# A change to a kernel

A Trainium2 kernel in Tile. Each change is traced through the code before it is run; then its result is given, and at the end why.

## The inputs

From the reference program:

~~~python
D_MODEL = 1024
BATCH = 1
SEQ = 512
DEPTH = 1
HEAD_DIM = 64
N_HEADS_A = 8
N_KV_A = 2
GROUP_A = N_HEADS_A // N_KV_A
N_HEADS_B = 8
WINDOW = 128
WIN_BLOCK = 128
T5_BUCKETS = 32
T5_MAX_DIST = 128
GRID_W = 64
NA_ROWS = 8
NA_COLS = 16
PEER_HEADS = 8
PEER_KEYS = 128
N_EXPERTS = PEER_KEYS * PEER_KEYS
PEER_QDIM = 256
PEER_HALF = PEER_QDIM // 2
PEER_TOPK = 16
PEER_CHUNK = 128
EPS = 1e-6
NEG = -1e30
W_QA = N_HEADS_A * HEAD_DIM
W_KVA = N_KV_A * HEAD_DIM
W_B = N_HEADS_B * HEAD_DIM
D_MIX = W_QA + W_B
D_IN = W_QA + 2 * W_KVA + 3 * W_B
IN_SPLITS = [W_QA, W_QA + W_KVA, W_QA + 2 * W_KVA, W_QA + 2 * W_KVA + W_B, W_QA + 2 * W_KVA + 2 * W_B]
A_Q_HEADS = 8
A_KV_HEADS = 2
A_GROUP = A_Q_HEADS // A_KV_HEADS
B_HEADS = 4
B_V_DIM = 2 * HEAD_DIM
A_Q = A_Q_HEADS * HEAD_DIM
A_KV = A_KV_HEADS * HEAD_DIM
B_QK = B_HEADS * 2 * HEAD_DIM
B_V = B_HEADS * B_V_DIM
MIX_WIDTH = A_Q + B_V
IN_WIDTH = A_Q + 2 * A_KV + 2 * B_QK + B_V
D_FF = 4 * D_MODEL
ROPE_THETA = 10000.0
def setup_inputs(seed=0):
    out = dict(first_inputs(seed))
    for name, value in second_inputs(seed + 1).items():
        if name != "x":
            out[name + "_2"] = value
    return out
def setup_inputs(seed=0):
    import zlib
    import numpy as np
    out = dict(_drawn_inputs(seed))
    spreads = {}
    factors = {'norm1_g': 4.501,
     'sink_a': 8.0,
     'out_norm_a': 4.168,
     'out_norm_b': 4.125,
     'a_q_norm_g_2': 8.0,
     'a_k_norm_g_2': 8.0,
     'b_q_norm_g_2': 5.29,
     'b_k_norm_g_2': 7.051,
     'lambda_q1_2': 5.926,
     'lambda_k1_2': 4.593,
     'lambda_q2_2': 4.564,
     'lambda_k2_2': 8.0}
    for name, (base, spread) in spreads.items():
        noise = np.random.default_rng([zlib.crc32(name.encode()), seed]).standard_normal(out[name].shape)
        drawn = base * np.exp(spread * noise) if base else spread * noise
        out[name] = __import__('jax').numpy.asarray(drawn.astype(out[name].dtype))
    for name, factor in factors.items():
        out[name] = (out[name] * factor).astype(out[name].dtype)
    return out
~~~

## The kernel

This version passes the check below. Parts that the changes do not touch are left out, as marked.

~~~python
from contextlib import ExitStack, contextmanager, nullcontext
import numpy as np
import concourse.bass as bass
import concourse.tile as tile
from concourse import mybir
F32 = mybir.dt.float32
F32R = mybir.dt.float32r
F16 = mybir.dt.float16
U32 = mybir.dt.uint32
I32 = mybir.dt.int32
AF = mybir.ActivationFunctionType
ALU = mybir.AluOpType
AX = mybir.AxisListType
PSUM = bass.MemoryType.PSUM
P = 128
T = 512
D = 1024
KD = 8
EPS = 1e-6
NEG = -1e30
ROWS, COLS = 8, 64
NCH = 128
GRP = 8
NPRE = 44
EARLY = 0
AT = 1
def _groups():
    pre, fresh = [list(range(*r, 2)) for r in ((0, NPRE), (NPRE, NCH))]
    ngrp, out = NCH // GRP, []
    for g in range(ngrp):
        n = 1 if g == 0 else (len(pre) + ngrp - g - 1) // (ngrp - g)
        pairs = [pre.pop(0) for _ in range(n)]
        pairs += [fresh.pop(0) for _ in range(GRP // 2 - n)]
        out.append([c + j for c in pairs for j in range(2)])
    assert not pre and not fresh
    return out
GROUPS = _groups()
RSQRT_SEED = float(0x5F3759DF)
BOFF = [0, 2, 5, 8, 10]
GSC = 2.0 ** 15
BAND = [(0, 2), (0, 3), (1, 4), (2, 4)]
VEC_COLS = {
    "b_ada": (0, 48), "norm1_g": (48, 8), "norm2_g": (56, 8), "final_g": (64, 8),
    "attn_norm_g_2": (72, 8), "mlp_norm_g_2": (80, 8), "out_norm_a": (88, 4),
    "out_norm_b": (92, 4), "sink_a": (96, 8), "b_subln_g_2": (104, 1),
}
NVEC = 105
def build(tc, a, out, stop=None, tap=None):
    nc = tc.nc
    PE, V, S, G = nc.tensor, nc.vector, nc.scalar, nc.gpsimd
# ... lines 51 to 53 left out
    def nm(s):
        cnt[0] += 1
        return f"{s}_{cnt[0]}"
    def taps(name, ap):
        if tap and name in tap:
            st(tap[name], ap)
    def f(ap):
        return ap.bitcast(F32)
    def bc(ap, axis, shape):
        return ap.unsqueeze(axis).broadcast_to(shape)
    with (
        tc.tile_pool(name="const", bufs=1) as cp,
        tc.tile_pool(name="act", bufs=1) as actp,
        tc.tile_pool(name="w", bufs=1) as wp,
        tc.tile_pool(name="ps", bufs=2, space=PSUM) as pp,
        tc.tile_pool(name="dr", bufs=1, space=bass.MemoryType.DRAM) as dp,
    ):
        phase = [None]
        PSB = {"mm": 2, "S": 3, "T": 2, "O": 1}
        def psum(tag="mm"):
            return pp.tile([P, T], F32, name=nm("p" + tag), tag=tag, bufs=PSB[tag])
        TB = {"sq": 2, "nt": 2, "ot": 2, "g": 2, "acc": 2}
        pools = {}
        def scoped(key, **kw):
            es = ExitStack()
            pools[key] = es.enter_context(tc.tile_pool(name=nm(key), **kw))
            return es
        def big(name="g"):
            tag = name if name in TB else "g"
            return pools["tmp"].tile([P, T], F32, name=nm(name), tag=tag, bufs=TB[tag])
        def small(name, n=4):
            return cp.tile([P, n], F32, name=nm(name), tag=f"sm{n}", bufs=4 if n == 16 else 12)
        def tmp(name, shape=(P, T), dt=F32, bufs=2):
            return phase[0].tile(list(shape), dt, name=nm(name), tag=name, bufs=bufs)
        ident = cp.tile([P, P], F32, name="ident")
        ones = cp.tile([P, P], F32, name="ones")
        vec = cp.tile([P, NVEC], F32, name="vec")
        ada = cp.tile([P, 48], F32, name="ada")
        rrs = cp.tile([P, T], F32, name="rrs")
        xt = cp.tile([P, KD, T], F32, name="xt")
        ah = actp.tile([P, KD, T], F32R, name="ah")
        al = actp.tile([P, KD, T], F32R, name="al")
        def vcol(name):
            o, n = VEC_COLS[name]
            return vec[:, o:o + n]
        def rawtile():
            return wp.tile([P, 1024], F32, name=nm("wr"), tag="wr", bufs=3)
        def wtile():
            return wp.tile([P, 1024], F32R, name=nm("w"), tag="w", bufs=6)
        def load_split(src, dst=None):
            raw = rawtile()
            hi, lo = dst or (wtile(), wtile())
            ld(raw, src)
            S.copy(hi, raw)
            G.tensor_tensor(lo, raw, f(hi), op=ALU.subtract)
            return hi, lo
        def mm3(ps, wh, wl, xh, xl, first, last):
            PE.matmul(ps, wh, xh, start=first, stop=False)
            PE.matmul(ps, wh, xl, start=False, stop=False)
            PE.matmul(ps, wl, xh, start=False, stop=last)
        firsts = []
        def start(srcs, ws=None):
            ws = ws or [load_split(s) for s in srcs]
            ps, done = [], []
            def go(order=range(KD), tail=False):
                if not ps:
                    ps.extend(psum(t) for t in ("mm", "mm", "S", "O")[:len(ws)])
                n = len(done)
                last = n + len(order) == KD
                steps = [(k, j) for k in order[:-2 if tail else None] for j in range(len(ws))]
                if tail:
                    steps += [(k, j) for j in range(len(ws)) for k in order[-2:]]
                for k, j in steps:
                    (hi, lo), c = ws[j], slice(k * P, (k + 1) * P)
                    mm3(ps[j], hi[:, c], lo[:, c], ah[:, k], al[:, k],
                        not n and k == order[0], last and k == order[-1])
                done.extend(order)
                if len(done) == KD:
                    firsts.extend(ps)
            return go
        def linear_t(src, tag="mm", queued=True):
            if firsts and queued:
                return firsts.pop(0)
            hi, lo = load_split(src)
            ps = psum(tag)
            for k in range(KD):
                c = slice(k * P, (k + 1) * P)
                mm3(ps, hi[:, c], lo[:, c], ah[:, k], al[:, k], k == 0, k == KD - 1)
            return ps
        def to_rows(ps):
            sb = big("cp")
            S.copy(sb, ps)
            pr = psum("mm")
            for t in range(4):
                PE.transpose(pr[:, t * P:(t + 1) * P], sb[:, t * P:(t + 1) * P], ident)
            return pr
        def rsqrt(y, v, scale, src=None):
            V.tensor_scalar(v, v if src is None else src, scale, EPS, op0=ALU.mult, op1=ALU.add)
            V.tensor_scalar(y.bitcast(I32), v.bitcast(I32), 1, None, op0=ALU.logical_shift_right)
            V.tensor_scalar(y.bitcast(I32), y.bitcast(I32), -1.0, RSQRT_SEED, op0=ALU.mult, op1=ALU.add)
            t = small("nr", max(8, v.shape[1]))[:, :v.shape[1]]
            for _ in range(3):
                V.scalar_tensor_tensor(t, y, -0.5, y, op0=ALU.mult, op1=ALU.mult)
                V.tensor_tensor(t, t, v, op=ALU.mult)
                V.scalar_tensor_tensor(y, t, 1.5, y, op0=ALU.add, op1=ALU.mult)
        class Sums:
            def __init__(self, n, acc=None, tile=None, scale=None, eng=G):
                self.n, self.i, self.acc = n, 0, acc or (lambda: big("acc"))
                self.tile = tile or (lambda: big("sq"))
                self.scale, self.eng = scale, eng
            def add(self, x):
                kw = {} if self.scale is None else {"scale": self.scale[:, self.i:self.i + 1]}
                if self.i == 0:
                    self.acc = self.acc()
                sq = self.acc if self.i == 0 else self.tile()
                S.activation(sq, x, AF.Square, **kw)
                self.i += 1
                if self.i == self.n:
                    self.last = sq
                elif self.i > 1:
                    self.eng.tensor_tensor(self.acc, sq, self.acc, op=ALU.add)
            def columns(self):
                parts = [self.acc] if self.n == 1 else [self.acc, self.last]
                ps = psum("T")
                for t in range(4):
                    for j, p in enumerate(parts):
                        PE.matmul(ps[:, t * P:(t + 1) * P], p[:, t * P:(t + 1) * P], ones,
                                  start=j == 0, stop=j == len(parts) - 1)
                return ps.rearrange("p (t n) -> p t n", t=4)[:, :, 0]
        def spread(y):
            dg = big("dg")
            ps = psum("T")
            for t in range(4):
                c = slice(t * P, (t + 1) * P)
                V.tensor_scalar(dg[:, c], ident, y[:, t:t + 1], None, op0=ALU.mult)
                PE.matmul(ps[:, c], ones, dg[:, c], start=True, stop=True)
            return ps
        def token_rstd(sums, dim):
            v, y = small("v"), small("y")
            rsqrt(y, v, 1.0 / dim, sums.columns())
            return y
        def rstd_of(sums, dim):
            return spread(token_rstd(sums, dim))
        def rstd(tiles, dim):
            sums = Sums(len(tiles))
            for x in tiles:
                sums.add(x)
            return rstd_of(sums, dim)
        def split_to(k, src, bias=None, pool=False):
            if bias is None:
                S.copy(ah[:, k], src)
                (G if pool else V).tensor_tensor(al[:, k], src, f(ah[:, k]), op=ALU.subtract)
            elif pool:
                S.activation(src, src, AF.Identity, bias=bias)
                S.copy(ah[:, k], src)
                G.tensor_tensor(al[:, k], src, f(ah[:, k]), op=ALU.subtract)
            else:
                S.activation(ah[:, k], src, AF.Identity, bias=bias)
                V.scalar_tensor_tensor(al[:, k], src, bias, f(ah[:, k]), op0=ALU.add, op1=ALU.subtract)
        def scaled_to_act(k, gcol):
            if k % 2:
                t = big("nt")
                S.activation(t, xt[:, k], AF.Copy, scale=gcol[:, k:k + 1])
                split_to(k, t, None, True)
            else:
                S.activation(ah[:, k], xt[:, k], AF.Copy, scale=gcol[:, k:k + 1])
                V.scalar_tensor_tensor(al[:, k], xt[:, k], gcol[:, k:k + 1], f(ah[:, k]),
                                       op0=ALU.mult, op1=ALU.subtract)
        def norm_k(k, gcol, rr, shift=None):
            t = big("nt")
            V.scalar_tensor_tensor(t, xt[:, k], gcol[:, k:k + 1], rr, op0=ALU.mult, op1=ALU.mult)
            split_to(k, t, None if shift is None else shift[:, k:k + 1], k % 2 == 1)
        def norm_to_act(gcol, rr, shift=None):
            for k in range(KD):
                norm_k(k, gcol, rr, shift)
        def unperm(ap):
            return ap.rearrange("p (c r) -> p r c", r=ROWS)
        def plain(ap):
            return ap
        def evac_q(pool, ps_rows, view, scale):
            qs = pool.tile([P, T], F32R, name=nm("qs"), tag="qs", bufs=4)
            src = view(ps_rows)
            o = lambda ap: ap.rearrange("p (r c) -> p r c", r=ROWS) if view is unperm else ap
            S.activation(o(qs[0:64]), src, AF.Copy, scale=scale)
            V.scalar_tensor_tensor(o(qs[64:128]), src, scale, o(f(qs[0:64])), op0=ALU.mult, op1=ALU.subtract)
            return qs
        def evac_k(pool, ps_rows, view, tag="ks", bufs=8):
            k1 = pool.tile([P, T], F32R, name=nm("k1"), tag=tag, bufs=bufs)
            k2 = pool.tile([P, T], F32R, name=nm("k2"), tag=tag, bufs=bufs)
            src = view(ps_rows)
            o = lambda ap: ap.rearrange("p (r c) -> p r c", r=ROWS) if view is unperm else ap
            S.copy(o(k1[0:64]), src)
            V.tensor_tensor(o(k1[64:128]), src, o(f(k1[0:64])), op=ALU.subtract)
            S.copy(k2[64:128], f(k1[0:64]))
            V.tensor_copy(k2[0:64], f(k1[64:128]))
            return k1, k2
        def split_v(vst, ps):
            src = ps.rearrange("p (t h d) -> p t h d", t=4, d=64)
            S.copy(vst[:, :, :, 0], src)
            V.tensor_tensor(vst[:, :, :, 1], src, f(vst[:, :, :, 0]), op=ALU.subtract)
        def diag(col):
            d = phase[0].tile([P, P], F32, name=nm("diag"), tag="diag", bufs=4)
            G.tensor_tensor(d, ident, col.broadcast_to([P, P]), op=ALU.mult)
            return d
        def pv_out(po, dst, perm):
            t = big("ot")[0:64]
            S.copy(t, po[64:128])
            i0, i1 = po[0:64], t
            if perm:
                i0 = i0.rearrange("p (r c) -> p r c", r=ROWS)
                i1 = i1.rearrange("p (r c) -> p r c", r=ROWS)
                dst = unperm(dst)
            V.tensor_tensor(dst, i0, i1, op=ALU.add)
        def residual(src, xsrc, gate=None, acc=None, r=None, each=None):
            for n in range(KD):
                x = big("xr")
                ld(x, xsrc[:, n])
                ps = linear_t(src[n])
                if gate is None:
                    V.scalar_tensor_tensor(x, x, vcol("final_g")[:, n:n + 1], r, op0=ALU.mult, op1=ALU.mult)
                    V.tensor_tensor(xt[:, n], ps, x, op=ALU.add)
                else:
                    ins = V.scalar_tensor_tensor(xt[:, n], ps, gate[:, n:n + 1], x, op0=ALU.mult, op1=ALU.add)
                if acc is not None:
                    acc.add(xt[:, n])
                if each is not None:
                    with tc.issue_after(ins.ins):
                        each(n)
        V.memset(ones, 1.0)
        st(ident, a["ident"])
        st(vec, a["vecs"])
        shift1, scale1, gate1 = ada[:, 0:8], ada[:, 8:16], ada[:, 16:24]
        shift2, scale2, gate2 = ada[:, 24:32], ada[:, 32:40], ada[:, 40:48]
        def ada_unit(jt, raw, silu, pool=False):
            ld(raw, a["w_ada"][jt])
            if pool:
                G.tensor_tensor(raw, raw, silu, op=ALU.mult)
                S.activation(raw, raw, AF.Copy, accum_out=ada[:, jt:jt + 1])
            else:
                V.tensor_tensor_reduce(raw, raw, silu, scale=1.0, scalar=0.0, op0=ALU.mult, op1=ALU.add,
                                       accum_out=ada[:, jt:jt + 1])
        def ada_bias(cols):
            V.tensor_tensor(ada[:, cols], ada[:, cols], vcol("b_ada")[:, cols], op=ALU.add)
        tmp_scope = scoped("tmp", bufs=2)
        with tc.tile_pool(name="b1", bufs=1) as bp:
            phase[0] = bp
            ca = bp.tile([P, D], F32, name="ca")
            ld(ca, a["c"])
            S.activation(ca, ca, AF.Silu)
            cd = dp.tile([P, D], F32, name="cd")
            st(cd, ca)
            pt = [[bp.tile([P, 2, 3, 256], F32R, name=f"pt{i}{j}") for j in "hl"] for i in range(2)]
            vsb = bp.tile([P, 4, 8, 2, 64], F32R, name="vsb")
            def spare(n):
                return bp.tile([P, 10 * P], F32, name=nm("ar"), tag=("s", "bb")[n % 2], bufs=2)[:, :D]
# ... lines 309 to 316 left out
            gm = cp.tile([P, 8], F32, name="gm1")
            ws = []
            for k in range(KD):
                for j in range(2):
                    ada_unit(k + 8 * j, spare(j), ca, j == 0 and k % 2 == 1)
                if k < 4:
                    ws.append(load_split(w1[(4, 5, 0, 1)[k]], (wv[:, :1024], wv[:, 1024:2048]) if k == 3 else None))
                ada_bias(slice(k, k + 9, 8))
                V.scalar_tensor_tensor(gm[:, k:k + 1], scale1[:, k:k + 1], 1.0, vcol("norm1_g")[:, k:k + 1],
                                       op0=ALU.add, op1=ALU.mult)
                norm_k(k, gm, rr, shift1)
# ... lines 328 to 336 left out
            def soft(qs, kk, bias, sink):
                mx, den, rd = small("mx"), small("den"), small("rd")
                pss = [psum("S") for _ in range(3)]
                st_ = bp.tile([P, 10 * P], F32, name=nm("s"), tag="s", bufs=2)
# ... lines 341 to 395 left out
            vsa = bp.tile([P, 4, 2, 2, 64], F32R, name="vsa")
            split_v(vsa, vtp)
            def proj_a(i):
                qps = linear_t(w1[i])
                qss = [evac_q(bp, qps[64 * j:64 * j + 64], unperm, 0.125) for j in range(2)]
                return [(0, i, j, qss[j], ks[(2 * i + j) // 4]) for j in range(2)]
            def proj_b(i):
                vtp = to_rows(linear_t(w1[14 + i]))
                split_v(vsb[:, :, 2 * i:2 * i + 2], vtp)
                qps = linear_t(w1[6 + i])
                qss = [evac_q(bp, qps[64 * j:64 * j + 64], plain, 0.125) for j in range(2)]
                kps = linear_t(w1[10 + i])
                kss = [evac_k(bp, kps[64 * j:64 * j + 64], plain) for j in range(2)]
                return [(1, i, j, qss[j], kss[j]) for j in range(2)]
            def front(hd):
                kind, i, j, qs, kk = hd
                h = 2 * i + j
                if kind == 0:
                    bt = bp.tile([P, 3 * P], F32, name=nm("ba"), tag="ba", bufs=2)
                    ld(bt, a["bias_a"][h])
                    return soft(qs, kk, lambda qt: bt[:, (BAND[qt][0] - qt + 1) * P:(BAND[qt][1] - qt + 1) * P],
                                vcol("sink_a")[:, h:h + 1])
                bt = bp.tile([P, 10 * P], F32, name=nm("bb"), tag="bb", bufs=2)
                ld(bt, a["bias_b"][h])
                return soft(qs, kk, lambda qt: bt[:, BOFF[qt] * P:BOFF[qt + 1] * P], None)
            def back(hd, sm):
                kind, i, j, _, _ = hd
                h = 2 * i + j
                vst = (lambda kt: vsb[:, kt, h]) if kind else (lambda kt: vsa[:, kt, h // 4])
                mix(sm, vst, pt[h % 2], o[64 * j:64 * j + 64, 4 * kind + i], kind == 0)
                if j == 1:
                    (acc_a, acc_b)[kind].add(o[:, 4 * kind + i])
                if j == 1:
                    ada_unit(16 + i + 4 * kind, rawtile(), ca)
            def out_norm(acc, g0, gn):
                rr = rstd_of(acc, 512)
                for k in range(4):
                    t = big("nt")
                    V.scalar_tensor_tensor(t, o[:, g0 + k], vcol(gn)[:, k:k + 1], rr, op0=ALU.mult, op1=ALU.mult)
                    split_to(g0 + k, t, None, k % 2 == 1)
# ... lines 436 to 461 left out
            def ada_pair(n):
                for j in range(2):
                    ada_unit(24 + 2 * n + j, spare(j), ca)
# ... lines 465 to 470 left out
        gm = cp.tile([P, 8], F32, name="gm2")
        V.scalar_tensor_tensor(gm, scale2, 1.0, vcol("norm2_g"), op0=ALU.add, op1=ALU.mult)
        go = start([a["w_query"][n] for n in range(3)])
# ... lines 474 to 476 left out
        gd = dp.tile([16, P, NCH * 32], F32, name="gd")
        zd = dp.tile([NPRE, P, T], F32, name="zd")
        z_scope = scoped("z", bufs=1)
        def ztile():
            return pools["z"].tile([P, T], F32, name=nm("z"), tag="z", bufs=3)
        def sumtile():
            return pools["x"].tile([P, T], F32, name=nm("s"), tag="s", bufs=3)
        def xtile():
            return pools["x"].tile([P, 1024], F32R, name=nm("wx"), tag="wx", bufs=5)
        tmats = {}
        def fast_scopes():
            t_scope, x_scope = scoped("t", bufs=1), scoped("x", bufs=1)
            for n in "hl":
                tmats[n] = pools["t"].tile([P, 4, 4, 256], F32R, name=nm("t" + n), tag="t" + n)
            return t_scope, x_scope
        def t_operands(k):
            th, tl = tmats["h"], tmats["l"]
            b1, b2 = sumtile(), sumtile()
            t4 = f(xtile()).rearrange("p (i t) -> p i t", i=4)
            V.tensor_tensor(b1, f(ah[:, k]), f(al[:, k]), op=ALU.add)
            V.tensor_tensor(b2, f(ah[:, k + 4]), f(al[:, k + 4]), op=ALU.add)
            V.tensor_tensor(t4[:, 0], b1[:, 256:], b1[:, :256], op=ALU.subtract)
            V.tensor_tensor(t4[:, 1], b2[:, 256:], t4[:, 0], op=ALU.subtract)
            V.tensor_tensor(t4[:, 2], b2[:, 256:], b1[:, 256:], op=ALU.subtract)
            V.tensor_tensor(t4[:, 3], t4[:, 1], b2[:, :256], op=ALU.subtract)
            S.copy(th[:, k], t4)
            V.tensor_tensor(tl[:, k], t4, f(th[:, k]), op=ALU.subtract)
        def fast_pair(src, c, act, out):
# ... lines 505 to 513 left out
            def product(a, b, ps, w, eng=G):
                wv = w.rearrange("p (i a b) -> p i a b", i=2, a=2)
                hi, lo = wv[:, 0], wv[:, 1]
                S.copy(hi, a)
                eng.tensor_tensor(lo, a, f(hi), op=ALU.subtract)
                for k in range(4):
                    wh, wl = w[:, k * P:(k + 1) * P], w[:, 512 + k * P:512 + (k + 1) * P]
                    PE.matmul(ps, wh, b[0][:, k], start=k == 0, stop=False)
                    PE.matmul(ps, wh, b[1][:, k], start=False, stop=False)
                    PE.matmul(ps, wl, b[0][:, k], start=False, stop=k == 3)
# ... lines 524 to 530 left out
            q = pools["z"].tile([P, 3, 256], F32, name=nm("q"), tag="q", bufs=1)
            u2 = pools["z"].tile([P, 256], F32, name=nm("u2"), tag="u2", bufs=1)
# ... lines 533 to 552 left out
        def plain_z(c, tag="mm"):
            z = ztile()
            S.activation(z, linear_t(a["u"][c], tag, False), AF.Gelu_apprx_tanh)
            return z
        def pre():
            for c in range(NPRE):
                st(zd[c], plain_z(c))
                yield
        pre = pre()
        with tc.tile_pool(name="tk", bufs=1) as kp:
            ee = [kp.tile([P, 4, 8, 16], F32, name=f"ee{i}") for i in range(3)]
            iot = kp.tile([P, P, 2], F16, name="iot")
# ... lines 565 to 567 left out
            io16 = kp.tile([P, 8, 2], F16, name="io16")
            V.tensor_copy(io16, iot[:, 0:16, 0].rearrange("p (a j) -> p a j", j=2))
            SH = (P, 2, 4, 16)
            HK = (P, 8, 16)
            def flat(ap):
                return ap.rearrange("p h t k -> p (h t) k")
            def stage2(pr):
# ... lines 575 to 635 left out
            with tc.tile_pool(name="qy", bufs=1) as yp:
                phase[0] = yp
                vv = yp.tile([P, 2, 8, 4, 16], F32, name="vv")
                ii = yp.tile([P, 2, 8, 4, 16], U32, name="ii")
                def sub_keys():
                    skh, skl = [], []
                    for g in range(2):
                        raw = rawtile()
                        hi = yp.tile([P, 8, P], F32R, name=f"skh{g}")
                        lo = yp.tile([P, 8, P], F32R, name=f"skl{g}")
# ... lines 646 to 653 left out
                for hh in range(16):
# ... lines 655 to 658 left out
                    ytile = lambda n, shape=(P, T), dt=F32, bufs=2: yp.tile(list(shape), dt, name=nm(n), tag=n, bufs=bufs)
# ... lines 660 to 669 left out
                    sc = ytile("sc", (P, 4, P))
# ... lines 671 to 688 left out
            with tc.tile_pool(name="gg", bufs=2) as gp:
                phase[0] = gp
                silu = gp.tile([P, D], F32, name="silu", bufs=1)
                ld(silu, cd)
                for tt in range(4):
# ... lines 694 to 701 left out
                    for sub in range(4):
                        gev = gp.tile([P, P, 32], F32, name=nm("gev"), tag="gev")
                        for q in range(2):
                            t0 = sub * 32 + q * 16
                            sh = [P, 8, P, 2]
                            lt, rh, rl = (gp.tile(sh, F16, name=nm(n), tag=n) for n in ("lt", "rh", "rl"))
# ... lines 708 to 725 left out
                        if sub % 2:
                            ada_unit(40 + 2 * tt + sub // 2, gp.tile([P, D], F32, name=nm("ar"), tag="ar"), silu)
# ... lines 728 to 731 left out
        if stop == "tk":
            with tc.tile_pool(name="dbg", bufs=2) as bp:
                for b in range(16):
                    g = bp.tile([P, NCH * 32], F32, name=nm("g"), tag="g")
# ... lines 736 to 741 left out
        def pinned():
            with tc.issue_after(pin[0].ins) if pin[0] is not None else nullcontext():
                yield
        def second_raw():
            return pools["x"].tile([P, 1024], F32, name=nm("xr"), tag="xr", bufs=2)
        def v_operands(m, b11, b21, pinned=pinned):
# ... lines 748 to 752 left out
            with pinned():
# ... lines 754 to 756 left out
                V.tensor_tensor(t4[:, 3], b2[:, :256], t4[:, 1], op=ALU.subtract)
                S.copy(th, t4)
                ins = V.tensor_tensor(tl, t4, f(th), op=ALU.subtract)
            if pinned is not nullcontext:
                pin[0] = ins
        def fast_prep(n, na, src):
# ... lines 763 to 765 left out
            ld(r1, src[n + 1])
            part = lambda t, s_: t.rearrange("p (m s d) -> p m s d", s=2, d=P)[:, :nf, s_]
            a11, a12, a21, a22 = part(r0, 0), part(r0, 1), part(r1, 0), part(r1, 1)
            sums = []
# ... lines 770 to 779 left out
            def parted(src, w):
                n = src.shape[1]
                S.copy(w[:, :n], src)
                G.tensor_tensor(w[:, n:2 * n], src, f(w[:, :n]), op=ALU.subtract)
                return w, n
# ... lines 785 to 791 left out
        def fast_down(n, ats, gate, w0, w1, sums):
            nf, na = len(vmats), len(ats)
            def raw(ws, i):
                w, n = ws[i >= 2 * nf]
                return [w[:, j * n + (i % (2 * nf)) * P:][:, :P] for j in range(2)]
            swt = lambda w, i, m: [w[:, T * j + (i * nf + m) * P:][:, :P] for j in range(2)]
            lft, rgt = slice(0, 256), slice(256, 512)
            act = lambda i, c: [t[:, c] for t in ats[i]]
            tmat = lambda i, m: [t[:, i - 1] for t in vmats[m]]
            def product(ps, w, x, plain=None, half=None):
                rest = range(2 * nf, na) if plain else ()
                for i in rest:
                    mm3(ps, *raw(plain, i), *act(i, half), i == 2 * nf, w is None and i == na - 1)
                for m in range(nf if w else 0):
                    mm3(ps, *w(m), *x(m), not rest and m == 0, m == nf - 1)
            p16 = psum("T")
            product(p16[:, lft], lambda m: raw(w0, 2 * m), lambda m: act(2 * m, lft))
            p23 = psum("S")
            product(p23[:, lft], lambda m: raw(w0, 2 * m + 1), lambda m: act(2 * m + 1, lft), w0, lft)
            product(p23[:, rgt], lambda m: swt(sums[1], 1, m), lambda m: act(2 * m + 1, rgt), w0, rgt)
            product(p16[:, rgt], lambda m: swt(sums[0], 1, m), lambda m: tmat(2, m))
            q = pools["z"].tile([P, 3, 256], F32, name=nm("q"), tag="q", bufs=1)
            u2 = pools["z"].tile([P, 256], F32, name=nm("u2"), tag="u2", bufs=1)
            S.copy(q[:, 0], p16[:, lft])
            V.tensor_tensor(u2, q[:, 0], p16[:, rgt], op=ALU.add)
            p57 = psum("S")
            product(p57[:, lft], lambda m: swt(sums[0], 0, m), lambda m: tmat(1, m))
            product(p57[:, rgt], lambda m: swt(sums[1], 0, m), lambda m: tmat(3, m))
            pin[0] = V.tensor_tensor(q[:, 1:3], p57.rearrange("p (i t) -> p i t", i=2), bc(u2, 1, [P, 2, 256]), op=ALU.add)
            z0 = q[:, 0:2].rearrange("p i t -> p (i t)")
            V.tensor_tensor(z0, z0, p23, op=ALU.add)
            p4 = psum("T")
            product(p4[:, lft], lambda m: raw(w1, 2 * m + 1), lambda m: tmat(4, m), w1, lft)
            product(p4[:, rgt], None, None, w1, rgt)
            z1 = ztile()
# ... lines 827 to 831 left out
        def add_out(n, ps, gate):
            if gate is None:
                V.tensor_tensor(xt[:, n], ps, xt[:, n], op=ALU.add)
            else:
                V.scalar_tensor_tensor(xt[:, n], ps, gate[:, n:n + 1], xt[:, n], op0=ALU.mult, op1=ALU.add)
        def down(ats, src, gate, done=None):
            na = len(ats)
            half = 3 * na // 4
            def run(ps, w, cs):
                for c in cs:
                    q = slice(c * P, (c + 1) * P)
                    mm3(ps, w[0][:, q], w[1][:, q], *ats[c], c == 0, c == na - 1)
            for n in range(KD):
                if n == 0:
# ... lines 846 to 851 left out
                    for cs in (range(half), range(half, na)):
                        for ps, w in zip(pss, ws):
                            run(ps, w, cs)
                if 2 <= n < (KD if done is None else KD - 2) and vmats:
                    if n % 2 == 0:
                        fast_down(n, ats, gate, *(prep if n == 2 else fast_prep(n, na, src)))
                else:
                    if n < 2:
                        ps = pss[n]
                    else:
                        w, ps = load_split(src[n]), psum()
                        run(ps, w, range(na))
                    add_out(n, ps, gate)
                if done is not None:
                    done(n)
        xd = dp.tile([P, KD, T], F32, name="xd")
        def final_sums(n):
            st(xd[:, n], xt[:, n])
            acc1.add(xt[:, n])
            acc2.add(xt[:, n])
        t_scope, x_scope = fast_scopes()
        def acc_tile():
            return f(xtile())[:, :T]
        acc1, acc2 = [Sums(KD, acc_tile, ztile, s, V) for s in (None, vcol("final_g"))]
        with tc.tile_pool(name="pe", bufs=1) as ep:
            phase[0] = ep
            def gate_tile():
                return second_raw().rearrange("p (b j t) -> p b j t", b=16, j=2)
            def gate_pair(c):
                gt = gate_tile()
                ld(gt.rearrange("p b e t -> p b (e t)"), gd[:, :, c * 32:(c + 2) * 32].rearrange("b p w -> p b w"))
                return gt
            def gated(z, gt, j):
                r3 = lambda ap: ap.rearrange("p (b t) -> p b t", t=32)
                V.tensor_tensor(r3(z), r3(z), gt[:, :, j], op=ALU.mult)
                xh, xl = [ep.tile([P, T], F32R, name=nm("a" + s), tag="a" + s, bufs=GRP) for s in "hl"]
                S.copy(xh, z)
                pin[0] = V.tensor_tensor(xl, z, f(xh), op=ALU.subtract)
                return xh, xl
            def early(n):
                if 1 <= n <= 4:
                    t_operands(n - 1)
            tv = ep.tile([P, 2, 4, 256], F32R, name="tv")
            for gi, chunks in enumerate(GROUPS):
# ... lines 896 to 900 left out
                for c in order:
                    gt = gate_pair(c)
                    def use(cc, z, gt=gt):
                        ats[cc] = gated(z, gt, cc % 2)
# ... lines 905 to 909 left out
                    elif gi == 0:
                        for j in range(2):
                            use(c + j, plain_z(c + j, "S"))
                    else:
                        fast_pair(a["u"], c, lambda z: S.activation(z, z, AF.Gelu_apprx_tanh), use)
                    if vmats and EARLY and c == order[AT]:
                        v_operands(0, ats[chunks[0]], ats[chunks[1]], nullcontext)
                after = early if gi == 0 else final_sums if gi == len(GROUPS) - 1 else None
                down([ats[c] for c in chunks], a["v"][gi], gate2, after)
        vmats.clear()
        pin[0] = None
        taps("x1p", xt)
        taps("ada", ada)
        if stop == "peer":
            return
        c1, c2 = acc1.columns(), acc2.columns()
        x_scope.close()
        t_scope.close()
        z_scope.close()
        TB["acc"] = 1
        tmp_scope = scoped("tmp", bufs=2)
        v1, v2, y1, y2 = small("v"), small("v"), small("y"), small("y")
        rsqrt(y1, v1, 1.0 / D, c1)
        V.tensor_tensor(v2, c2, y1, op=ALU.mult)
        V.tensor_tensor(v2, v2, y1, op=ALU.mult)
        rsqrt(y2, v2, 1.0 / D)
        y12 = small("y")
        V.tensor_tensor(y12, y1, y2, op=ALU.mult)
        r12 = spread(y12)
        g12 = cp.tile([P, 8], F32, name="g12")
        V.tensor_tensor(g12, vcol("final_g"), vcol("attn_norm_g_2"), op=ALU.mult)
        w2 = a["w_in_2"]
        go = start([w2[4], w2[5], w2[0]])
        norm_to_act(g12, r12)
        go()
        S.copy(rrs, spread(y1))
        with tc.tile_pool(name="b2", bufs=1) as bp:
            phase[0] = bp
            o = xt
            rowv = bp.tile([P, 8, 64], F32, name="rowv")
            ld(rowv, a["rowv"])
            lam = small("lam")
            gk = bp.tile([P, 64], F32, name="gk")
            V.tensor_tensor(gk, rowv[:, 2], rowv[:, 3], op=ALU.mult)
            sg = bp.tile([P, 1], F32, name="sg")
            V.tensor_scalar(sg, vcol("b_subln_g_2"), 1.0 - (0.8 - 0.6), None, op0=ALU.mult)
            PTB = 3
            VB0 = 2
            def pt_tiles():
                return [bp.tile([P, 4, 256], F32R, name=nm("pt" + s), tag="pt" + s, bufs=PTB) for s in "hl"]
            def stile():
                return bp.tile([P, T], F32, name=nm("s"), tag="s", bufs=6)
            def row_sums(ps, ss):
                row = qp.tile([P, T], F32, name=nm("row"), tag="row", bufs=3)
                S.copy(row, ps)
                sq = big("sq")
                S.activation(sq, ps, AF.Square)
                V.tensor_reduce(ss, sq.rearrange("p (g d) -> p g d", d=64), axis=AX.X, op=ALU.add)
                return row
            def normed(row, rs, tab=None, gmul=None):
                d3 = row.rearrange("p (g d) -> p g d", d=64)
                V.tensor_tensor(d3, d3, bc(rs, 2, [P, 8, 64]), op=ALU.mult)
                r4 = row.rearrange("p (t h d) -> p t h d", t=4, d=64)
                if gmul is not None:
                    V.tensor_tensor(d3, d3, bc(gmul, 1, [P, 8, 64]), op=ALU.mult)
                if tab is not None:
                    gc, gs = tab
                    rot = big("rot")
                    o4 = rot.rearrange("p (t h d) -> p t h d", t=4, d=64)
                    for b_ in range(2):
                        for s_ in range(2):
                            co, ci = 32 * b_ + 16 * s_, 32 * b_ + 16 * (1 - s_)
                            V.tensor_tensor(o4[:, :, :, co:co + 16], r4[:, :, :, ci:ci + 16],
                                            bc(gs[:, :, b_, s_], 2, [P, 4, 2, 16]), op=ALU.mult)
                    V.tensor_tensor(r4, r4, bc(gc, 2, [P, 4, 2, 64]), op=ALU.mult)
                    G.tensor_tensor(row, row, rot, op=ALU.add)
            def to_cols(row):
                pc = psum("T")
                for t in range(4):
                    PE.transpose(pc[:, t * P:(t + 1) * P], row[:, t * P:(t + 1) * P], ident)
                return pc
            def put_t(pst, pts, qt):
                hi = pts[0][:, :, (qt % 2) * P:(qt % 2 + 1) * P]
                lo = pts[1][:, :, (qt % 2) * P:(qt % 2 + 1) * P]
                src = pst.rearrange("p (j q) -> p j q", q=P)
                S.copy(hi, src)
                V.tensor_tensor(lo, src, f(hi), op=ALU.subtract)
            with tc.tile_pool(name="qk2", bufs=1) as qp:
                rope = big("rope").rearrange("p (a t d) -> p a t d", a=2, t=4)
                st(rope, a["rope"])
                tabs = []
                for gi in range(2):
                    gc = qp.tile([P, 4, 64], F32, name=f"gc{gi}")
                    gs = qp.tile([P, 4, 2, 2, 16], F32, name=f"gs{gi}")
                    V.tensor_tensor(gc, rope[:, 0], bc(rowv[:, gi], 1, [P, 4, 64]), op=ALU.mult)
                    g5 = rowv[:, gi].rearrange("p (b s w) -> p b s w", b=2, s=2)
                    r5 = rope[:, 1].rearrange("p t (b s w) -> p t b s w", b=2, s=2)
                    for s_ in range(2):
                        V.tensor_tensor(gs[:, :, :, s_], r5[:, :, :, s_], bc(g5[:, :, 1 - s_], 1, [P, 4, 2, 16]), op=ALU.mult)
                    tabs.append((gc, gs))
                lj = qp.tile([P, 2, 64], F32, name="lj")
                V.tensor_tensor(lj, rowv[:, 4:8:2], rowv[:, 5:8:2], op=ALU.mult)
                V.tensor_reduce(lam[:, 0:2], lj, axis=AX.X, op=ALU.add)
                S.activation(lam[:, 0:2], lam[:, 0:2], AF.Exp)
                V.tensor_tensor(lam[:, 2:3], lam[:, 0:1], lam[:, 1:2], op=ALU.subtract)
                V.tensor_scalar(lam[:, 2:3], lam[:, 2:3], 0.8 - 0.6, -1.0, op0=ALU.add, op1=ALU.mult)
                def one_row(src, tab):
                    ss, rs = small("ss", 8), small("rs", 8)
                    row = row_sums(to_rows(linear_t(src)), ss)
                    rsqrt(rs, ss, 1.0 / 64)
                    normed(row, rs, tab)
                    return row
                krow = one_row(w2[4], tabs[1])
                vsa = qp.tile([P, 4, 2, 2, 64], F32R, name="vsa2")
                split_v(vsa, to_rows(linear_t(w2[5])))
                vbh = qp.tile([P, 4, T], F32R, name="vbh")
                vbl = qp.tile([P, 4, T], F32R, name="vbl")
                ksa = []
                def pa(i):
                    qrow = one_row(w2[i], tabs[0])
                    yield
                    if i == 0:
                        kcp = to_cols(krow)
                        ksa.extend(evac_k(qp, kcp[64 * j:64 * j + 64], plain, "ksa", 4) for j in range(2))
                    qcp = to_cols(qrow)
                    yield [(0, 2 * i + j, evac_q(qp, qcp[64 * j:64 * j + 64], plain, 0.125), ksa[i // 2])
                           for j in range(2)]
                def vb(h):
                    vp = to_rows(linear_t(w2[14 + h])).rearrange("p (t d) -> p t d", t=4)
                    c = slice(h * P, (h + 1) * P)
                    S.copy(vbh[:, :, c], vp)
                    V.tensor_tensor(vbl[:, :, c], vp, f(vbh[:, :, c]), op=ALU.subtract)
                def pb(h):
                    if h >= VB0:
                        vb(h)
                    ss, rs = small("ss", 16), small("rs", 16)
                    qrow = row_sums(to_rows(linear_t(w2[6 + h])), ss[:, 0:8])
                    krow = row_sums(to_rows(linear_t(w2[10 + h])), ss[:, 8:16])
                    rsqrt(rs, ss, 1.0 / 64)
                    normed(qrow, rs[:, 0:8])
                    normed(krow, rs[:, 8:16], None, gk)
                    yield
                    qcp = to_cols(qrow)
                    qss = [evac_q(qp, qcp[64 * j:64 * j + 64], plain, 0.125) for j in range(2)]
                    kcp = to_cols(krow)
                    kss = [evac_k(qp, kcp[64 * j:64 * j + 64], plain, "ks", 6) for j in range(2)]
                    yield [(1, h, qss, kss)]
                def half_front(hd, hf):
                    kind, h, qs, kk = hd
                    res = []
                    for qt in (2 * hf, 2 * hf + 1):
                        mx, den = small("mx"), small("den")
                        qc = slice(qt * P, (qt + 1) * P)
                        if kind == 0:
# ... lines 1064 to 1066 left out
                            s = stile()
                            V.tensor_reduce(mx[:, 0:1], ps, axis=AX.X, op=ALU.max, negate=True)
                            S.activation(s, ps, AF.Exp, bias=mx[:, 0:1], accum_out=den[:, 0:1])
                            V.reciprocal(den[:, 2:3], den[:, 0:1])
                            S.activation(s, s, AF.Copy, scale=den[:, 2:3])
                            res.append(s)
                        else:
                            bt = qp.tile([P, T], F32, name=nm("bd"), tag="bd", bufs=2)
                            ld(bt, a["bias_d"][h][:, qt])
                            ss = []
                            for j in range(2):
                                ps = psum("S")
# ... lines 1079 to 1081 left out
                                V.tensor_tensor_reduce(s, ps, bt, scale=1.0, scalar=-3e38, op0=ALU.add, op1=ALU.max,
                                                       accum_out=mx[:, j:j + 1])
                                ss.append(s)
                            V.tensor_scalar(mx[:, 0:2], mx[:, 0:2], -1.0, None, op0=ALU.mult)
                            for j in range(2):
                                S.activation(ss[j], ss[j], AF.Exp, bias=mx[:, j:j + 1], accum_out=den[:, j:j + 1])
                            V.reciprocal(den[:, 2:4], den[:, 0:2])
                            V.tensor_tensor(den[:, 3:4], den[:, 3:4], lam[:, 2:3], op=ALU.mult)
                            S.activation(ss[0], ss[0], AF.Copy, scale=den[:, 2:3])
                            V.scalar_tensor_tensor(ss[0], ss[1], den[:, 3:4], ss[0], op0=ALU.mult, op1=ALU.add)
                            res.append(ss[0])
                    return res
                def half_back(hd, hf, res, po):
# ... lines 1095 to 1103 left out
                    for kt in range(4):
                        if kind == 0:
                            vst = vsa[:, kt, h // 4]
                            PE.matmul(pc, vst, pts[0][:, kt], start=kt == 0, stop=False)
                            PE.matmul(pc, vst, pts[1][:, kt], start=False, stop=kt == 3)
                        else:
                            c = slice(h * P, (h + 1) * P)
                            mm3(pc, vbh[:, kt, c], vbl[:, kt, c], pts[0][:, kt], pts[1][:, kt], kt == 0, kt == 3)
                def finish(hd, po):
                    kind, h, _, _ = hd
                    if kind == 0:
                        pv_out(po, o[64 * (h % 2):64 * (h % 2) + 64, h // 2], False)
                    else:
                        ov = big("ot")
                        S.copy(ov, po)
                        rr = rstd([ov], P)
                        V.scalar_tensor_tensor(o[:, 4 + h], ov, sg[:, 0:1], rr, op0=ALU.mult, op1=ALU.mult)
# ... lines 1121 to 1128 left out
                def do_back(hd, hf, res):
                    if hf == 0:
                        pos[id(hd)] = psum("O")
                    po = pos[id(hd)]
                    half_back(hd, hf, res, po)
                    if hf == 1:
                        finish(hd, po)
                for pi in range(8):
                    cur = nxt
                    steps = [(hd, hf) for hd in cur for hf in range(2)]
                    for si, (hd, hf) in enumerate(steps):
                        res = half_front(hd, hf)
                        if si == 0 and pi + 1 < 8:
                            next(gens[pi + 1])
                        if pi == 7:
                            ks = ((0, 1), (2, 4), (5,), (6,))[si]
                            if si == 0:
                                go = start([a["w_out_2"][n] for n in range(2)])
                            for k in ks:
                                split_to(k, o[:, k], None, k % 2 == 1)
                            go(ks)
                        if prev is not None:
                            do_back(*prev)
                        prev = (hd, hf, res)
# ... lines 1153 to 1156 left out
            for k in (7, 3):
                split_to(k, o[:, k])
            go((7, 3))
            acc = Sums(KD)
            residual(a["w_out_2"], xd, None, acc, rrs)
        taps("x3", xt)
        go = start([a["w_up"][n] for n in range(3)])
        for k in range(KD):
            scaled_to_act(k, vcol("mlp_norm_g_2"))
        y = token_rstd(acc, D)
        go(range(6))
        S.copy(rrs, spread(y))
        go((6, 7), True)
        tmp_scope.close()
        t_scope, x_scope = fast_scopes()
        z_scope = scoped("z", bufs=1)
        def relu2(z, src=None):
            V.scalar_tensor_tensor(z, z if src is None else src, 0.0, rrs, op0=ALU.max, op1=ALU.mult)
            S.activation(z, z, AF.Square)
        with tc.tile_pool(name="ml", bufs=1) as ep:
            def hidden(c, z):
                xh, xl = [ep.tile([P, T], F32R, name=nm("u" + s), tag="u" + s, bufs=GRP) for s in "hl"]
                S.copy(xh, z)
                pin[0] = V.tensor_tensor(xl, z, f(xh), op=ALU.subtract)
                ats.append((xh, xl))
            tv = ep.tile([P, 2, 4, 256], F32R, name="tv")
# ... lines 1183 to 1207 left out
    def unit_t(w):
        k, n = w.shape
        return c(w.reshape(k // P, P, n // P, P).transpose(2, 1, 0, 3).reshape(n // P, P, k))
# ... lines 1211 to 1237 left out
    def bucket(rel):
        n = np.abs(rel)
        large = 8 + sum((n >= th).astype(np.int64) for th in (12, 16, 23, 32, 46, 64, 91))
        return np.where(rel > 0, 16, 0) + np.where(n < 8, n, large)
# ... lines 1242 to 1258 left out
    bd = np.asarray(i["rel_bias_2"])[bucket(rel)].transpose(2, 0, 1)
# ... lines 1260 to 1268 left out
def kernel(**inputs):
# ... lines 1270 to 1273 left out
    aps = {k: nc.dram_tensor(f"in_{k}_dram", v.shape, mybir.dt.from_np(v.dtype), kind="ExternalInput").ap()
           for k, v in arrays.items()}
    out = nc.dram_tensor("out_0_dram", (P, KD, T), F32, kind="ExternalOutput").ap()
# ... lines 1277 to 1285 left out
~~~

## The check

Each version is built for the chip and then run in the instruction-level simulator with its race detector on. The run must end, and the outputs must be finite and agree with the reference within bounds. A version can fail by a data race, a semaphore race, a deadlock, NaN or inf, wrong values, a read of memory that it has not written, or a refusal by the build. The simulator fills memory that was never written with NaN and refuses most reads of bytes that still belong to an earlier tile. Tile gives a tile its slot at its first write; tiles of one tag take their slots in the order in which the code first writes them, while other ready work may be reordered; a deadlock over slots is found when the kernel is built.

## Change 1, to the kernel above

~~~diff
--- before.py
+++ after.py
@@ -140,9 +140,12 @@
                 c = slice(k * P, (k + 1) * P)
                 mm3(ps, hi[:, c], lo[:, c], ah[:, k], al[:, k], k == 0, k == KD - 1)
             return ps
-        def to_rows(ps):
+        def to_rows(ps, factor=None):
             sb = big("cp")
-            S.copy(sb, ps)
+            if factor is None:
+                S.copy(sb, ps)
+            else:
+                V.tensor_tensor(sb, ps, factor, op=ALU.mult)
             pr = psum("mm")
             for t in range(4):
                 PE.transpose(pr[:, t * P:(t + 1) * P], sb[:, t * P:(t + 1) * P], ident)
@@ -210,9 +213,9 @@
             else:
                 S.activation(ah[:, k], src, AF.Identity, bias=bias)
                 V.scalar_tensor_tensor(al[:, k], src, bias, f(ah[:, k]), op0=ALU.add, op1=ALU.subtract)
-        def scaled_to_act(k, gcol):
-            if k % 2:
-                t = big("nt")
+        def scaled_to_act(k, gcol, pool=True):
+            if k % 2 and pool:
+                t = big("sc")
                 S.activation(t, xt[:, k], AF.Copy, scale=gcol[:, k:k + 1])
                 split_to(k, t, None, True)
             else:
@@ -865,10 +868,14 @@
                 if done is not None:
                     done(n)
         xd = dp.tile([P, KD, T], F32, name="xd")
+        g12 = cp.tile([P, 8], F32, name="g12")
+        V.tensor_tensor(g12, vcol("final_g"), vcol("attn_norm_g_2"), op=ALU.mult)
         def final_sums(n):
             st(xd[:, n], xt[:, n])
             acc1.add(xt[:, n])
             acc2.add(xt[:, n])
+            for k in {5: (4, 5, 0, 1, 2, 3), 6: (6,), 7: (7,)}.get(n, ()):
+                scaled_to_act(k, g12, False)
         t_scope, x_scope = fast_scopes()
         def acc_tile():
             return f(xtile())[:, :T]
@@ -922,7 +929,11 @@
         taps("ada", ada)
         if stop == "peer":
             return
+        w2 = a["w_in_2"]
+        go = start([w2[4], w2[5], w2[0]])
+        go((4, 5, 0, 1, 2, 3))
         c1, c2 = acc1.columns(), acc2.columns()
+        go((6, 7))
         x_scope.close()
         t_scope.close()
         z_scope.close()
@@ -933,16 +944,12 @@
         V.tensor_tensor(v2, c2, y1, op=ALU.mult)
         V.tensor_tensor(v2, v2, y1, op=ALU.mult)
         rsqrt(y2, v2, 1.0 / D)
+        r12, q12 = small("r12", 16), small("q12", 16)
         y12 = small("y")
         V.tensor_tensor(y12, y1, y2, op=ALU.mult)
-        r12 = spread(y12)
-        g12 = cp.tile([P, 8], F32, name="g12")
-        V.tensor_tensor(g12, vcol("final_g"), vcol("attn_norm_g_2"), op=ALU.mult)
-        w2 = a["w_in_2"]
-        go = start([w2[4], w2[5], w2[0]])
-        norm_to_act(g12, r12)
-        go()
-        S.copy(rrs, spread(y1))
+        each = lambda ap: ap.rearrange("p (a t h) -> p a t h", a=2, t=4)
+        V.tensor_copy(each(r12), y12.unsqueeze(1).unsqueeze(3).broadcast_to([P, 2, 4, 2]))
+        V.tensor_tensor(q12, r12, r12, op=ALU.mult)
         with tc.tile_pool(name="b2", bufs=1) as bp:
             phase[0] = bp
             o = xt
@@ -955,6 +962,14 @@
             V.tensor_scalar(sg, vcol("b_subln_g_2"), 1.0 - (0.8 - 0.6), None, op0=ALU.mult)
             PTB = 3
             VB0 = 2
+            r12s = bp.tile([P, T], F32, name="r12s")
+            S.copy(r12s, spread(y12))
+            S.copy(rrs, spread(y1))
+            def head_rstd(rs, ss):
+                n = ss.shape[1]
+                V.tensor_tensor(ss, ss, q12[:, :n], op=ALU.mult)
+                rsqrt(rs, ss, 1.0 / 64)
+                V.tensor_tensor(rs, rs, r12[:, :n], op=ALU.mult)
             def pt_tiles():
                 return [bp.tile([P, 4, 256], F32R, name=nm("pt" + s), tag="pt" + s, bufs=PTB) for s in "hl"]
             def stile():
@@ -1016,12 +1031,12 @@
                 def one_row(src, tab):
                     ss, rs = small("ss", 8), small("rs", 8)
                     row = row_sums(to_rows(linear_t(src)), ss)
-                    rsqrt(rs, ss, 1.0 / 64)
+                    head_rstd(rs, ss)
                     normed(row, rs, tab)
                     return row
                 krow = one_row(w2[4], tabs[1])
                 vsa = qp.tile([P, 4, 2, 2, 64], F32R, name="vsa2")
-                split_v(vsa, to_rows(linear_t(w2[5])))
+                split_v(vsa, to_rows(linear_t(w2[5]), r12s))
                 vbh = qp.tile([P, 4, T], F32R, name="vbh")
                 vbl = qp.tile([P, 4, T], F32R, name="vbl")
                 ksa = []
@@ -1035,7 +1050,7 @@
                     yield [(0, 2 * i + j, evac_q(qp, qcp[64 * j:64 * j + 64], plain, 0.125), ksa[i // 2])
                            for j in range(2)]
                 def vb(h):
-                    vp = to_rows(linear_t(w2[14 + h])).rearrange("p (t d) -> p t d", t=4)
+                    vp = to_rows(linear_t(w2[14 + h]), r12s).rearrange("p (t d) -> p t d", t=4)
                     c = slice(h * P, (h + 1) * P)
                     S.copy(vbh[:, :, c], vp)
                     V.tensor_tensor(vbl[:, :, c], vp, f(vbh[:, :, c]), op=ALU.subtract)
@@ -1045,7 +1060,7 @@
                     ss, rs = small("ss", 16), small("rs", 16)
                     qrow = row_sums(to_rows(linear_t(w2[6 + h])), ss[:, 0:8])
                     krow = row_sums(to_rows(linear_t(w2[10 + h])), ss[:, 8:16])
-                    rsqrt(rs, ss, 1.0 / 64)
+                    head_rstd(rs, ss)
                     normed(qrow, rs[:, 0:8])
                     normed(krow, rs[:, 8:16], None, gk)
                     yield
~~~

### Trace

**Step 1. The hunks.**
- `to_rows` gains `factor`: either `S.copy(sb, ps)` or `V.tensor_tensor(sb, ps, factor)`, with sb from `big("cp")` (tag "g").
- `scaled_to_act` gains `pool`. Its temporary moves from tag "nt" to `big("sc")`, which falls back to tag "g".
- `g12` (const pool, 32 bytes per partition) is now made before `final_sums`. `final_sums` now also writes ah/al for k = 4,5,0,1,2,3 at n=5, k=6 at n=6 and k=7 at n=7.
- After the experts, `start([w2[4], w2[5], w2[0]])` and `go` run around the two `columns()` calls (PSUM tags mm, mm, S and T, T).
- `spread(y12)` and `norm_to_act` are removed. `r12` and `q12` come from `small(.., 16)`, tag "sm16", shape [128,16].
- `r12s` ([128,512] F32, 2 KiB per partition) is added in `bp`. `rrs` is now written inside b2. `head_rstd` is added.
- `one_row` and `pb` call `head_rstd`. `vsa` and `vb` pass `r12s`.

**Step 2. Is the new `to_rows` operand legal?** `ps` is the only PSUM input, and `r12s` and `sb` are in SBUF. The Trainium skill's PSUM page allows a VectorE instruction one tensor input from PSUM, and here there is exactly one. `r12s` is [P, T] with one factor per token along the free axis, the layout `spread` gives, and `ps` has tokens along the free axis before the transpose. It is written by `S.copy(r12s, spread(y12))` before `split_v(vsa, ...)`. Closed.

**Step 3. Are xt columns final when `scaled_to_act` reads them?** In the last group `done` is set, so `fast_down` runs at n=2 and n=4, covering 2,3 and 4,5, and n=0,1,6,7 go through `add_out`. At n=5 columns 0 to 5 are in place (the `fast_down` tail is left out, but the earlier `st(xd[:, n], xt[:, n])` relies on the same values). At n=6 and n=7 `add_out` precedes `done(n)`. With `pool=False` every k takes the `else` branch, so `big` is not called while "tmp" is closed. That branch writes ah by ScalarE and al by VectorE from f(ah), and Tile supplies the semaphores. Earlier readers of ah (such as gi 0's `plain_z` and `t_operands`) come before in code. Columns written are 4,5,0,1,2,3,6,7: all eight, before `go` reads them.

**Step 4. Weights and PSUM at the moved `start`.** Three `load_split` calls take six "w" tiles of `bufs=6`. `go` takes mm, mm, S, and `columns` takes T, T. Per-tag limits are mm 2, S 3, T 2. `done` goes from 6 to 8 at `go((6, 7))`, so `first` is true only for k=4 and `last` only for k=7, and `firsts` receives three tiles. No other accumulation enters those banks. `to_rows` later asks for a third mm tile, but the first mm has its only reader in the copy just before, so it frees. `spread(y12)` asks for T after c1 and c2, whose last readers (`rsqrt(y1, v1, .., c1)` and the V multiply of c2) do not wait on it. Closed.

**Step 5. Does the algebra hold?** ah now lacks the token factor r, so projections are smaller by r. The head sum of squares is multiplied by q12 = r², then `rsqrt` gives 1/sqrt(r²·ss/64 + EPS), then the result is multiplied by r. That equals the old normalised scale, EPS included. The columns of r12 run (a, t, h): index 8a + 2t + h. Row groups run g = 2t + h, with a = 0 for q and 1 for k in `pb`. `y12.unsqueeze(1).unsqueeze(3)` is [P,1,4,1], broadcast to [P,2,4,2]. The v paths get `r12s`. Values match.

**Step 6. Slots of tag "sm16".** `small` reads `tag=f"sm{n}", bufs=4 if n == 16 else 12`, so "sm16" has four slots.

New tiles: `r12, q12 = small("r12", 16), small("q12", 16)`. r12 is first written by `V.tensor_copy(each(r12), ...)`, q12 by `V.tensor_tensor(q12, r12, r12)`. Both are read by every `head_rstd`, up to the last one, so neither can be released earlier. Slots taken: 2 of 4.

The first `pb`: `ss, rs = small("ss", 16), small("rs", 16)`. `row_sums` writes ss[:, 0:8] (slot 3) and ss[:, 8:16]. `head_rstd(rs, ss)` has n = 16, scales ss in place, and calls `rsqrt(rs, ss, 1.0 / 64)`. There y = rs is first written by the shift (slot 4). Slots taken: 4 of 4.

Next, `t = small("nr", max(8, v.shape[1]))[:, :v.shape[1]]`. With v.shape[1] = 16 this is `small("nr", 16)`, the same tag. Its first write, `V.scalar_tensor_tensor(t, y, -0.5, y, ...)`, needs a fifth slot.

**Step 7. Can any of the four be released before that write?**
- ss: it is read by `V.tensor_tensor(t, t, v)`, which needs t. Not released.
- rs: each Newton pass reads and rewrites it after t, then `normed` reads it. Not released.
- r12: `V.tensor_tensor(rs, rs, r12[:, :n])` follows `rsqrt` and needs its finished rs. Not released, even if this were the only `pb`.
- q12: this `pb` has already read it, but later heads read it again. `for pi in range(8)` draws on `gens`, whose construction is left out; four B heads are implied by vbh's four column blocks and by o[:, 4 + h]. Each later `pb` first writes its own ss in the same tag, after this nr in code order, so q12's last read lies behind the blocked write.

All four holders wait on an instruction behind t's first write, and t waits on a slot. The cycle is complete.

**Step 8. Did the passing kernel fit?** There one `pb` held ss, rs and nr, three of four slots, and all three freed without outside help. The count 3 + 2 = 5 against 4 is what changed. `one_row` uses n = 8: its ss, rs and nr fall in "sm8" with 12 slots, so it is not affected, and the slices r12[:, :8] and q12[:, :8] are only reads.

**Step 9. Remaining places.** The "sc" temporary in the MLP prologue takes tag "g" with two slots while "tmp" is open, and each is released after `split_to`. `rrs` is written in b2 before `residual` reads it. y12 and y1 stay live a little longer in "sm4", where v1, v2, y1, y2 and y12 take 5 of 12 slots. `r12s` adds 2 KiB in `bp`; the total cannot be formed from the printed lines.

**Step 10. Weighing.** The only fault found is the fifth live tile in the four-slot tag "sm16". It does not depend on schedule, because tiles of one tag are first written in code order. It should appear at build time as a slot deadlock, in the first B head's `rsqrt`, before any value is computed. The forecast is a deadlock.

Verdict before the run: it deadlocks (chance of passing: 3 in 100).

### Result

The version deadlocked.

~~~text
DeadlockException: Deadlock detected!
Tile bd_3681_21981 (needed by I-21982, InstDMACopy from kernel.py::1090) is waiting for a slot of tag 'bd' of pool 'qk2' (bufs=2); all of that tag's slots are held by bd_3650_21844, bd_3657_21865.
Tile nr_3600_21663 (needed by I-21664, InstTensorScalarPtr from kernel.py::159) is waiting for a slot of tag 'sm16' of pool 'const' (bufs=4); all of that tag's slots are held by q12_3528_21298, r12_3527_21297, rs_3583_21572, ss_3582_21571.
Tile row_3717_22121 (needed by I-22122, InstTensorCopy from kernel.py::979) is waiting for a slot of tag 'row' of pool 'qk2' (bufs=3); all of that tag's slots are held by row_3590_21611, row_3598_21654, row_3670_21924.
Tile w_3865_22740 (needed by I-22743, InstTensorCopy from kernel.py::107) is waiting for a slot of tag 'w' of pool 'w' (bufs=6); all of that tag's slots are held by w_3804_22460, w_3805_22461, w_3849_22655, w_3850_22656, w_3857_22697, w_3858_22698.
Tile pmm_3806_22465 (needed by I-22466, InstMatmult from kernel.py::111) is waiting for a slot of tag 'mm' of pool 'ps' (bufs=2); all of that tag's slots are held by pmm_3716_22116, pmm_3724_22159.
Tile wr_3962_23155 (needed by I-23158, InstDMACopy from kernel.py::106) is waiting for a slot of tag 'wr' of pool 'w' (bufs=3); all of that tag's slots are held by wr_3864_22739, wr_3946_23070, wr_3954_23112.
If the tiles on a line above must be live at the same time, raise bufs= for their tag or give some of them another tag.
  line 1292, in kernel: with tile.TileContext(nc) as tc:
~~~

## Trying a fix

Steps 6 and 7 already found this fault. The message's line for nr_3600_21663 confirms them: its 'sm16' slots (bufs=4) are held by q12_3528_21298, r12_3527_21297, rs_3583_21572 and ss_3582_21571. A repair can keep the two persistent factors out of the rotating tag.

~~~diff
--- before.py
+++ after.py
@@ -945,5 +945,6 @@
         V.tensor_tensor(v2, v2, y1, op=ALU.mult)
         rsqrt(y2, v2, 1.0 / D)
-        r12, q12 = small("r12", 16), small("q12", 16)
+        r12 = cp.tile([P, 16], F32, name="r12")
+        q12 = cp.tile([P, 16], F32, name="q12")
         y12 = small("y")
         V.tensor_tensor(y12, y1, y2, op=ALU.mult)
~~~

With r12 and q12 in const tiles of their own, the first pb holds ss, rs and nr, three of four 'sm16' slots, as before the change. The other lines of the message probably wait behind that nr. The new tiles add 128 bytes per partition before padding in every phase, beside the 2 KiB of r12s; left-out lines keep the space total open. The removed deadlock may also have hidden a value fault, but Step 5's algebra holds, so a pass is likely. Chance of passing: 86 in 100.

The patched version passed the check.

The run confirms that own storage for `r12` and `q12` removes the deadlock and that no fault hid behind it for this check; the patched version was not run on a chip. The patch cures the fault and keeps the whole change. It gives up 128 bytes per partition, before padding, in the const pool. How much space is left stays unknown. The pass bears out the forecast's guess that the other stalls waited, directly or through one another, behind `nr`.

## Why change 1 failed

The deciding rule, that tiles of one tag share its `bufs` slots and a new tile waits until one is released, comes from the Tile rules and is confirmed by the message; the count of four comes from `bufs=4 if n == 16 else 12`. Before the change no 16-column tile in the printed code outlived its head, so the slots rotated among the B heads' own tiles.

On a chip. The build stops while the instructions are being ordered, so no program exists and nothing reaches a chip.

The trace in hindsight. The forecast of a deadlock was right. Steps 6 and 7 decided it, and Step 8's count of three for the passing kernel is correct.

Step 1 is false where it says "`spread(y12)` and `norm_to_act` are removed": only `norm_to_act(g12, r12)` goes; `spread(y12)` moves into `S.copy(r12s, spread(y12))`, as Step 2 quotes.

Step 3 leaned on the left-out tail of `fast_down`, and Step 7 inferred four B heads because the building of `gens` is left out. The patched version keeps the early ah/al writes, the scaling and `r12s`. Its pass settles Step 9's open question of whether the space suffices, and supports Steps 3 to 5 under this check.

To carry over. When a change adds tiles that stay live across later calls through a helper that picks the tag by size, count them with every tile the called routines take from that same tag, including temporaries such as `nr` inside `rsqrt`, against its `bufs`.
